# A change to a kernel

A Trainium2 kernel in Tile. Each change is traced through the code before it is run; then its result is given, and at the end why.

## The inputs

From the reference program:

~~~python
D_MODEL = 1024
BATCH = 1
SEQ = 1024
DEPTH = 1
DEC_BATCH = 8
DEC_SEQ = 4
PAST_LEN = 8192
PAGE_SIZE = 128
D_MIX = 2 * D_MODEL
S5_WIDTH = D_MIX // 4
S5_GROUP = 16
S5_GROUPS = S5_WIDTH // S5_GROUP
S5_STATE = 64
SSD_WIDTH = D_MIX - S5_WIDTH
SSD_HEAD_DIM = 64
SSD_HEADS = SSD_WIDTH // SSD_HEAD_DIM
SSD_GROUPS = 4
SSD_STATE = 128
SSD_CONV = 4
SSD_CHUNK = 128
SSD_XBC = SSD_WIDTH + 2 * SSD_GROUPS * SSD_STATE
IN_WIDTH = S5_WIDTH + SSD_WIDTH + SSD_XBC + SSD_HEADS
D_FF = ((8 * D_MODEL // 3 + 255) // 256) * 256
EPS = 1e-6
kernel_name = "hymba_s5_ssd_macaron_step"
_first_inputs = setup_inputs
_narrow_inputs = setup_inputs
~~~

The reference program's inputs, by name, type and shape:

~~~text
x_prompt: float32 [1, 1024, 1024]
x_sample: float32 [8, 4, 1024]
state_s5_re: float32 [1, 8, 32, 64]
state_s5_im: float32 [1, 8, 32, 64]
state_ssd: float32 [1, 8, 24, 64, 128]
state_conv: float32 [1, 8, 3, 2560]
ffn1_norm: float32 [1, 1024]
ffn1_w_gate: float32 [1, 1024, 2816]
ffn1_w_up: float32 [1, 1024, 2816]
ffn1_w_down: float32 [1, 2816, 1024]
mix_norm: float32 [1, 1024]
w_in: float32 [1, 1024, 4632]
s5_lambda_re: float32 [1, 32, 64]
s5_lambda_im: float32 [1, 32, 64]
s5_log_step: float32 [1, 32]
s5_b_re: float32 [1, 32, 64, 16]
s5_b_im: float32 [1, 32, 64, 16]
s5_c_re: float32 [1, 32, 16, 64]
s5_c_im: float32 [1, 32, 16, 64]
s5_d: float32 [1, 32, 16]
s5_w_glu: float32 [1, 512, 512]
s5_b_glu: float32 [1, 512]
ssd_conv_w: float32 [1, 4, 2560]
ssd_conv_b: float32 [1, 2560]
ssd_dt_bias: float32 [1, 24]
ssd_a_log: float32 [1, 24]
ssd_d: float32 [1, 24]
ssd_norm: float32 [1, 1536]
w_out: float32 [1, 2048, 1024]
ffn2_norm: float32 [1, 1024]
ffn2_w_gate: float32 [1, 1024, 2816]
ffn2_w_up: float32 [1, 1024, 2816]
ffn2_w_down: float32 [1, 2816, 1024]
final_norm: float32 [1024]
~~~

## The kernel

This version passes the check below. Parts that the changes do not touch are left out, as marked.

~~~python
from collections import deque
from contextlib import ExitStack
import numpy as np
import concourse.bass as bass
import concourse.tile as tile
from concourse import mybir
F32 = mybir.dt.float32
F32R = mybir.dt.float32r
I32 = mybir.dt.int32
AF = mybir.ActivationFunctionType
ALU = mybir.AluOpType
PSUM = bass.MemoryType.PSUM
DRAM = bass.MemoryType.DRAM
T = 1056
TP = 1024
BW = 352
BLOCKS = [(0, BW), (BW, BW), (2 * BW, BW)]
KD = 8
NH = 22
G4 = 4
NG5 = 32
NPAIR = 16
EPS = 1e-6
RND = 12582912.0
ADD, SUB, MUL = ALU.add, ALU.subtract, ALU.mult
class Slots:
    def __init__(self, pool, n, shape, dt, name):
        self.free = [pool.tile(shape, dt, name=f"{name}{i}") for i in range(n)]
    def get(self):
        return self.free.pop(0)
    def put(self, *t):
        self.free.extend(t)
class Build:
    def __init__(self, tc, a, o):
        self.tc, self.nc, self.a, self.o = tc, tc.nc, a, o
        self.bg = [deque(), deque()]
        self.since = [0, 0]
    def tt(self, out, x, y, op, eng=None):
        (eng or self.nc.vector).tensor_tensor(out, x, y, op=op)
    def ts(self, out, x, s1, op0, s2=None, op1=None, eng=None):
        e = eng or self.nc.vector
        if s2 is None:
            e.tensor_scalar(out, x, s1, None, op0=op0)
        else:
            e.tensor_scalar(out, x, s1, s2, op0=op0, op1=op1)
    def stt(self, out, x, s, y, op0, op1):
        self.nc.vector.scalar_tensor_tensor(out, x, s, y, op0=op0, op1=op1)
    def act(self, out, x, f, **k):
        self.nc.scalar.activation(out, x, f, **k)
    def cmul(self, outr, outi, ar, ai, br, bi, t1, t2):
        self.tt(t1, ai, bi, MUL)
        self.tt(t2, ar, br, MUL)
        self.tt(outr, t2, t1, SUB)
        self.tt(t1, ar, bi, MUL)
        self.tt(t2, ai, br, MUL)
        self.tt(outi, t1, t2, ADD)
    def later(self, gap, fn, q=0):
        self.bg[q].append((gap, fn))
    def tick(self):
        for q in range(2):
            self.since[q] += 1
            while self.bg[q] and self.since[q] >= self.bg[q][0][0]:
                _, fn = self.bg[q].popleft()
                self.since[q] = 0
                fn()
    def flush(self, q=0):
        while self.bg[q]:
            self.bg[q].popleft()[1]()
        self.since[q] = 0
    def bank(self):
        t = self.ring.popleft()
        self.ring.append(t)
        return t
    def abank(self):
        t = self.aring.popleft()
        self.aring.append(t)
        return t
# ... lines 78 to 99 left out
    def w_next(self):
        i = self.wi
        self.wi += 1
        self.w_pump()
        return i, self.wt[i]
    def w_done(self, i):
        self.wsp_free.put(*self.wt.pop(i))
    def dense(self, w, base, rhs, evac, kmajor=False, blocks=BLOCKS, M=128, step=None):
        nc = self.nc
        wh, wl = w
        K = len(rhs)
        step = M if step is None else step
        ps = {}
        def unit(k, b):
            c0, n = blocks[b]
            if k == 0:
                ps[b] = self.bank()
            p = ps[b][0:M, 0:n]
            kc = slice(base + k * step, base + k * step + M)
            xh, xl = rhs[k][0][:, c0:c0 + n], rhs[k][1][:, c0:c0 + n]
            nc.tensor.matmul(p, wh[:, kc], xh, start=(k == 0), stop=False)
            nc.tensor.matmul(p, wh[:, kc], xl, start=False, stop=False)
            nc.tensor.matmul(p, wl[:, kc], xh, start=False, stop=(k == K - 1))
            if k == K - 1:
                evac(b, c0, n, p)
            self.tick()
        if kmajor:
            for k in range(K):
                for b in range(len(blocks)):
                    unit(k, b)
        else:
            for b in range(len(blocks)):
                for k in range(K):
                    unit(k, b)
    def norm_tile(self, k, wcol, sq):
        x = self.x[k]
        hi, lo = self.xn[k]
        w = wcol[:, k:k + 1]
        self.act(hi, x, AF.Copy, scale=w)
        self.stt(lo, x, w, hi.bitcast(F32), MUL, SUB)
        if k == 0:
            self.act(self.acc, x, AF.Square)
        else:
            self.act(sq, x, AF.Square)
            self.tt(self.acc, self.acc, sq, ADD, self.nc.gpsimd)
    def rs_col(self, sums, n, y):
        nc = self.nc
        ps = self.abank()
        for c in range(9):
            m = min(128, T - c * 128)
            nc.tensor.matmul(ps[0:m, c:c + 1], sums[:, c * 128:c * 128 + m], self.ones[:, 0:1], start=True, stop=True)
        v, t = self.rv, self.rt
        nc.vector.memset(v, 1.0)
        self.ts(v[:, 0:8], ps[:, 0:8], 1.0 / n, MUL, EPS, ADD)
        self.ts(v[0:32, 8:9], ps[0:32, 8:9], 1.0 / n, MUL, EPS, ADD)
        self.act(t, v, AF.Sqrt)
        nc.vector.reciprocal(y, t)
        for _ in range(2):
            self.tt(t, y, y, MUL)
            self.tt(t, t, v, MUL)
            self.ts(t, t, -0.5, MUL, 1.5, ADD)
            self.tt(y, y, t, MUL)
    def rs_row(self, y, d):
        nc = self.nc
        ps = self.abank()
        nc.tensor.transpose(ps[0:9, 0:128], y, self.ident)
        nc.vector.tensor_copy(self.rr, ps[0:9, 0:128])
        nc.sync.dma_start(d, self.rr)
    def rs_load(self, d, dst):
        row = d.rearrange("a b -> (a b)")[0:T].rearrange("(o t) -> o t", o=1)
        self.nc.sync.dma_start(dst, row.broadcast_to([128, T]))
    def rs_steps(self, n, y, d, dst, gap0=14):
        self.later(gap0, lambda: self.rs_col(self.acc, n, y))
        self.later(3, lambda: self.rs_row(y, d))
        if dst is not None:
            self.later(0, lambda: self.rs_load(d, dst))
    def ffn(self, first, fin=None, last=None):
        nc = self.nc
        H = {}
        def gate_up(h):
            G = self.G
            i, w = self.w_next()
            def ev_gate(b, c0, n, p):
                c = slice(c0, c0 + n)
                g = self.tmp()
                self.tt(g[:, 0:n], p, self.rs[:, c], MUL)
                self.act(G[:, c], g[:, 0:n], AF.Silu)
                self.tt(G[:, c], G[:, c], self.rs[:, c], MUL, nc.gpsimd)
# ... lines 188 to 191 left out
            def ev_up(b, c0, n, p):
                c = slice(c0, c0 + n)
                g = self.tmp()
                self.tt(g[:, 0:n], p, G[:, c], MUL)
                self.act(hh[:, c], g[:, 0:n], AF.Copy)
                self.tt(hl[:, c], g[:, 0:n], hh[:, c].bitcast(F32), SUB)
# ... lines 198 to 206 left out
                    def ev(b, c0, n, p, m=m):
                        x = self.x[m][:, c0:c0 + n]
                        self.stt(x, p, 0.5, x, MUL, ADD)
# ... lines 210 to 224 left out
        else:
            down([NH - 2, NH - 1])
    def tmp(self):
        t = self.tb.popleft()
        self.tb.append(t)
        return t
    def ffn_pool(self, st):
        P = st.enter_context(self.tc.tile_pool(name="ffn", bufs=1))
        self.H = Slots(P, 6, [128, T], F32R, "h")
        self.G = P.tile([128, T], F32, name="G")
        self.sq = P.tile([128, T], F32, name="sq")
        return P
    def build(self):
        tc, nc, a, o = self.tc, self.nc, self.a, self.o
        with ExitStack() as st:
            st.enter_context(tc.manual_schedule())
            P = st.enter_context(tc.tile_pool(name="all", bufs=1))
            self.D = st.enter_context(tc.tile_pool(name="dram", bufs=1, space=DRAM))
            pp = st.enter_context(tc.tile_pool(name="pp", bufs=1, space=PSUM))
            banks = [pp.tile([128, 512], F32, name=f"b{i}") for i in range(8)]
            self.ring, self.aring = deque(banks[0:6]), deque(banks[6:8])
            self.banks = banks
            xn = Slots(P, 16, [128, T], F32R, "xn")
            self.xn = [(xn.get(), xn.get()) for _ in range(KD)]
            self.x = [P.tile([128, T], F32, name=f"x{k}") for k in range(KD)]
            self.rs = P.tile([128, T], F32, name="rs")
            self.acc = P.tile([128, T], F32, name="acc")
            self.wraw_free = Slots(P, 2, [128, 1024], F32, "wr")
            self.wsp_free = Slots(P, 6, [128, 1024], F32R, "ws")
            self.tb = deque([P.tile([128, 384], F32, name=f"tb{i}") for i in range(4)])
            self.ident = P.tile([128, 128], F32, name="ident")
            self.ones = P.tile([128, 128], F32, name="ones")
            self.nrm = P.tile([128, 4, 8], F32, name="nrm")
            self.rv, self.rt = P.tile([128, 9], F32, name="rv"), P.tile([128, 9], F32, name="rt")
            self.ry, self.rr = P.tile([128, 9], F32, name="ry"), P.tile([9, 128], F32, name="rr")
            self.rsd = [self.D.tile([9, 128], F32, name=f"rsd{i}") for i in range(7)]
            self.r8, self.a4 = P.tile([128, NPAIR], F32, name="r8"), P.tile([128, 2, NPAIR], F32, name="a4")
            self.wseq, self.wd, self.wp, self.wi, self.wraw, self.wt = self.weights(), 0, 0, 0, {}, {}
            nc.scalar.dma_start(self.nrm, a["nrm"])
            for k in range(KD):
                nc.scalar.dma_start(self.x[k], a["x"][:, k, :])
            nc.vector.memset(self.ones, 1.0)
            nc.gpsimd.affine_select(self.ident, self.ones, pattern=[[-1, 128]], compare_op=ALU.is_equal, fill=0.0,
                                    base=0, channel_multiplier=1)
            with ExitStack() as ph:
                F = self.ffn_pool(ph)
                self.w_pump()
                for k in range(KD):
                    self.norm_tile(k, self.nrm[:, 0], self.sq)
                self.rs_steps(1024, self.ry, self.rsd[0], self.rs)
                self.ffn(lambda: self.s5_prep(F), lambda m: self.norm_tile(m, self.nrm[:, 1], self.sq))
                self.flush()
            self.mixer()
            with ExitStack() as ph:
                self.ffn_pool(ph)
                self.rs_steps(1024, self.ry, self.rsd[6], self.rs)
                self.ffn(None, None, self.final)
    def final(self, rhs):
# ... lines 283 to 285 left out
        def finish(b):
# ... lines 287 to 289 left out
            nc.tensor.matmul(ps[:, 0:n], self.ones, self.acc[:, c], start=True, stop=True)
            v, y, t = self.acc[:, c], self.rs[:, c], self.tmp()[:, 0:n]
            self.ts(v, ps[:, 0:n], 1.0 / 1024, MUL, EPS, ADD)
            self.act(y, v, AF.Abs_reciprocal_sqrt)
# ... lines 294 to 298 left out
            for m in range(KD):
                x = self.x[m][:, c]
                self.tt(x, x, y, MUL, nc.gpsimd if m % 3 == 2 else nc.vector)
                nc.sync.dma_start(self.o["y"][:, m, c], x)
        for b in range(3):
# ... lines 304 to 306 left out
                def ev(_, c0, n, p, m=m):
                    x = self.x[m][:, c]
                    self.stt(x, p, 0.5, x, MUL, ADD)
                    t = self.acc[:, c] if m == 0 else self.tmp()[:, 0:n]
                    self.act(t, x, AF.Square)
                    if m:
                        self.tt(self.acc[:, c], self.acc[:, c], t, ADD, nc.gpsimd)
                    self.act(x, x, AF.Copy, scale=self.nrm[:, 3, m:m + 1])
# ... lines 315 to 323 left out
        def ffn(f):
            gu, dn = a["gu" + f], a["dn" + f]
            s = []
            for n in range(NH // 2):
                s += [gu[2 * n, 0], gu[2 * n, 1]]
                if n:
                    s += [dn[n - 1, 0], dn[n - 1, 1]]
                s += [gu[2 * n + 1, 0], gu[2 * n + 1, 1]]
            return s + [dn[NH // 2 - 1, 0], dn[NH // 2 - 1, 1]]
# ... lines 333 to 339 left out
    def s5_prep(self, F):
        nc, a, D = self.nc, self.a, self.D
        L = self.later
        f = lambda name, *s, dt=F32: F.tile([128, *s], dt, name=name)
# ... lines 344 to 346 left out
        dsk = F.tile([16, NG5], F32, name="dsk")
# ... lines 348 to 354 left out
        kt = F.tile([16, 4, 240], F32, name="kt")
        kd = F.tile([16, 4, 16], F32, name="kd")
        e8 = f("e8", 2, NPAIR)
        tab = f("tab", 2, 2, 128)
        self.dV = D.tile([128, NPAIR, 2, 128], F32, name="dV")
        self.dW = D.tile([128, NPAIR, 2, 128], F32, name="dW")
        self.dT = D.tile([128, NG5, 128], F32, name="dT")
        self.dTab = D.tile([128, NPAIR, 2, 128], F32, name="dTab")
        tt, ts, stt = self.tt, self.ts, self.stt
        V = {}
        def new():
            return tiny.popleft()
        def free(*t):
            tiny.extend(t)
# ... lines 369 to 383 left out
        self.i32 = f("i32", 16, dt=I32)
        def load():
            nc.sync.dma_start(par, a["s5p"])
            nc.sync.dma_start(dsk, a["s5d"])
            nc.gpsimd.memset(kt, 0.0)
        def mag():
            V["step"] = new()
            exp_(V["step"], lst)
            x, V["mag"] = new(), new()
            tt(x, lre, V["step"], MUL)
            exp_(V["mag"], x)
            free(x)
# ... lines 396 to 471 left out
        def coef():
# ... lines 473 to 489 left out
            R, I = (t[:, :, None].broadcast_to(sh) for t in (fr, fi))
# ... lines 491 to 508 left out
        def kern(sl):
# ... lines 510 to 520 left out
            sh = [16, 4, 16]
            tt(kd, self.ident[0:16, None, 0:16].broadcast_to(sh), dsk[:, 4 * sl:4 * sl + 4, None].broadcast_to(sh), MUL)
            tt(kt[:, :, 112:128], kt[:, :, 112:128], kd, ADD)
            for s in range(8):
                nc.sync.dma_start(self.dT[16 * s:16 * s + 16, 4 * sl:4 * sl + 4], kt[:, :, 16 * s:16 * s + 128])
        def doubleus(sl):
            s2 = slice(2 * sl, 2 * sl + 2)
            sh = [128, 2, 8, 16]
            v = lambda t: t[:, s2, None, :].broadcast_to(sh)
            aR, aI = (t[:, s2, 0:8, None].broadcast_to(sh) for t in (pwr, pwi))
            q = lambda t: t[:, 0:256].rearrange("p (g n h) -> p g n h", g=2, n=8)
            self.cmul(wr, wi, v(bbr), v(bbi), aR, aI, q(t1), q(t2))
        def turn(sl):
            ps = self.abank()
            for i in range(2):
                for j, t in enumerate((wr, wi)):
                    nc.tensor.transpose(ps[:, (2 * i + j) * 128:(2 * i + j + 1) * 128],
                                        t[:, i].rearrange("p n h -> p (n h)"), self.ident)
            self.act(we.rearrange("p i j c -> p (i j c)"), ps, AF.Copy)
            nc.sync.dma_start(self.dW[:, 2 * sl:2 * sl + 2], we)
        def table(sl, part):
# ... lines 542 to 546 left out
            for n in ((1, 2, 4, 8, 16), (32, 64))[part]:
                sh = [128, 2, n]
                u1, u2 = (t[:, 0:2 * n].rearrange("p (g n) -> p g n", n=n) for t in (t1, t2))
                bR, bI = (t[:, :, n - 1:n].broadcast_to(sh) for t in (c, s))
                self.cmul(c[:, :, n:2 * n], s[:, :, n:2 * n], c[:, :, 0:n], s[:, :, 0:n], bR, bI, u1, u2)
            if part == 1:
                u1, u2 = (t[:, 0:256].rearrange("p (g n) -> p g n", g=2) for t in (t1, t2))
                self.unit(c, s, u1, u2)
                nc.sync.dma_start(self.dTab[:, s2], tab)
        L(6, load)
        for fn in (mag, angle, quadrant, powers, coef):
            L(16, fn)
# ... lines 559 to 561 left out
            for part in range(2):
                L(12, lambda sl=sl, part=part: table(sl, part))
    def unit(self, c, s, u1, u2):
        self.tt(u1, c, c, MUL)
        self.tt(u2, s, s, MUL)
        self.tt(u1, u1, u2, ADD)
        self.ts(u1, u1, -0.5, MUL, 1.5, ADD)
        self.tt(c, c, u1, MUL)
        self.tt(s, s, u1, MUL)
    def mixer(self):
        tc, nc, a, o, D = self.tc, self.nc, self.a, self.o, self.D
        L = self.later
        self.ring, self.aring = deque(self.banks[0:4]), deque(self.banks[4:8])
        self.dU = D.tile([128, NG5, 144], F32, name="dU")
        self.dY = D.tile([512, 8, 136], F32, name="dY")
        self.dC = D.tile([4, 5, 128, T], F32, name="dC")
        self.dZ = D.tile([4, 3, 128, T], F32, name="dZ")
        self.dO = D.tile([4, 3, 128, T], F32, name="dO")
        self.dA = D.tile([9, 24, 128], F32, name="dA")
        with ExitStack() as st:
            M = st.enter_context(tc.tile_pool(name="m1", bufs=1))
            f = lambda name, *s: M.tile([128, *s], F32, name=name)
            self.raw, self.cacc, self.csm = f("raw", 1152), f("cacc", 1083), f("csm", 32)
            cw, cb_ = f("cw", 20, 4), f("cb", 20)
            self.hist = deque(f(f"hist{i}", 8, 3) for i in range(2))
            self.cst = deque(f(f"cst{i}", 9, 3) for i in range(2))
            self.bglu, self.wn, self.dcol = f("bglu", 4), f("wn", 12), f("dcol", 12)
            self.dt, self.acum, self.dtd = f("dt", 9, 24), f("acum", 9, 24), f("dtd", 9, 24)
            self.cd, self.cds = f("cd", 8, 24), f("cds", 8, 24)
            self.cmask = f("cmask", 128)
            self.smask = M.tile([32, 32], F32, name="smask")
            self.bmask = M.tile([96, 8], F32, name="bmask")
            for t, n in ((cw, "cw"), (cb_, "cb"), (self.bglu, "bglu"), (self.wn, "wn"), (self.dcol, "dcol")):
                nc.sync.dma_start(t, a[n])
            nc.gpsimd.memset(self.raw, 0.0)
            def xbc(g, j):
                ti = 5 * g + j
                i, w = self.w_next()
                raw, ca = self.raw, self.cacc
                rb = raw[:, 1027:1083].rearrange("p (b q) -> p b q", q=7)
                hist, cst = self.hist[0], self.cst[0]
                self.hist.rotate(1)
                self.cst.rotate(1)
                nc.sync.dma_start(hist, a["hist"][:, ti])
                def ev(b, c0, n, p):
                    m = min(n, TP - c0)
                    self.tt(raw[:, 3 + c0:3 + c0 + m], p[:, 0:m], self.rs[:, c0:c0 + m], MUL)
                    if m < n:
                        v = lambda t: t.rearrange("p (b q) -> p b q", q=4)
                        self.tt(rb[:, :, 3:7], v(p[:, m:n]), v(self.rs[:, TP:T]), MUL)
                        nc.gpsimd.tensor_copy(rb[:, :, 0:3], hist)
                self.dense(w, 0, self.xn, ev)
                self.w_done(i)
                self.act(ca[:, 0:1080], raw[:, 0:1080], AF.Identity, scale=cw[:, ti, 0:1], bias=cb_[:, ti:ti + 1])
                def tap(k):
                    self.stt(ca[:, 0:1080], raw[:, k:1080 + k], cw[:, ti, k:k + 1], ca[:, 0:1080], MUL, ADD)
                def state():
                    nc.gpsimd.tensor_copy(cst[:, 0], raw[:, 1024:1027])
                    nc.gpsimd.tensor_copy(cst[:, 1:9], rb[:, :, 4:7])
                def out():
                    self.act(ca[:, 0:TP], ca[:, 0:TP], AF.Silu)
                    self.act(self.csm.rearrange("p (b l) -> p b l", l=4),
                             ca[:, 1027:1083].rearrange("p (b q) -> p b q", q=7)[:, :, 0:4], AF.Silu)
                    nc.scalar.dma_start(self.dC[g, j, :, 0:TP], ca[:, 0:TP])
                    nc.scalar.dma_start(self.dC[g, j, :, TP:T], self.csm)
                    nc.scalar.dma_start(o["conv"][:, ti], cst)
                L(1, lambda: (tap(1), state()), 1)
                L(2, lambda: tap(2), 1)
                L(2, lambda: tap(3), 1)
                L(2, out, 1)
            def zed(g, j):
                i, w = self.w_next()
                def ev(b, c0, n, p):
                    t = self.tmp()[:, 0:n]
                    self.tt(t, p, self.rs[:, c0:c0 + n], MUL)
                    self.act(t, t, AF.Silu)
                    nc.scalar.dma_start(self.dZ[g, j, :, c0:c0 + n], t)
                self.dense(w, 0, self.xn, ev)
                self.w_done(i)
            def group(g):
                for j in range(5):
                    xbc(g, j)
                if g == 3:
                    self.flush(1)
                    for j, t in enumerate((self.raw[:, 0:T], self.cacc[:, 0:T])):
                        nc.sync.dma_start(t, self.dO[0, j])
                for j in range(3):
                    zed(g, j)
            with ExitStack() as s5:
                S = s5.enter_context(tc.tile_pool(name="s5", bufs=1))
                us = self.raw.rearrange("p (s c) -> p s c", s=8)
                self.rs_steps(1024, self.ry, self.rsd[1], self.rs)
                for ft in range(4):
                    i, w = self.w_next()
                    def ev(b, c0, n, p):
                        m = min(n, TP - c0)
                        v = lambda t: t.rearrange("p (j s) -> p s j", s=8)
                        self.tt(us[:, :, 8 + c0 // 8:8 + (c0 + m) // 8], v(p[:, 0:m]), v(self.rs[:, c0:c0 + m]), MUL)
                        if m < n:
                            v = lambda t: t.rearrange("p (b l) -> p l b", l=4)
                            self.tt(us[:, 0:4, 0:8], v(p[:, m:n]), v(self.rs[:, TP:T]), MUL)
                            nc.gpsimd.tensor_copy(us[:, 4:8, 136:144], us[:, 0:4, 0:8])
                    self.dense(w, 0, self.xn, ev, kmajor=(ft == 0))
                    self.w_done(i)
                    for s in range(8):
                        d = self.dU[(7 - s) * 16:(8 - s) * 16, 8 * ft:8 * ft + 8].rearrange("h g c -> g h c")
                        nc.sync.dma_start(d, us[:, s])
                i, w = self.w_next()
                dtT = self.cacc
                def ev(b, c0, n, p):
                    nc.vector.tensor_copy(dtT[0:24, c0:c0 + n], p)
                self.dense(w, 0, self.xn, ev, M=24)
                self.w_done(i)
                nc.gpsimd.memset(self.raw[:, 0:3], 0.0)
                self.ssd_prep(S, dtT)
                self.s5_steps(S)
                group(0)
                self.flush()
            with ExitStack() as sd:
                S = sd.enter_context(tc.tile_pool(name="ssd", bufs=1))
                self.ssd_tiles(S)
                for g in range(1, 4):
                    self.ssd_steps(g - 1)
                    group(g)
                self.ssd_steps(3)
                for fn in self.tail:
                    L(8, fn)
                self.mix_out()
    def ssd_prep(self, S, dtT):
        nc, a, L = self.nc, self.a, self.later
        f = lambda name, *s: S.tile([128, *s], F32, name=name)
# ... lines 693 to 695 left out
        bsame = S.tile([32, 32], F32, name="bsame")
        trib = S.tile([32, 32], F32, name="trib")
        lam = S.tile([32, 8, 24], F32, name="lam")
        big = S.tile([24, T], F32, name="acT")
        fl = lambda t: t.rearrange("p c h -> p (c h)")
        dt, acum, dtd = self.dt, self.acum, self.dtd
        def first():
            nc.sync.dma_start(row, a["dtrow"].broadcast_to([128, 48]))
            ge, g = ALU.is_ge, nc.gpsimd
            g.affine_select(tri, self.ones, pattern=[[1, 128]], compare_op=ge, fill=0.0, base=0, channel_multiplier=-1)
            self.ts(self.cmask, tri, -1.0, ADD, 1e30, MUL)
# ... lines 707 to 714 left out
        def turn():
# ... lines 716 to 720 left out
            self.tt(x[:, 0:8], ps[:, 0:192].rearrange("p (c h) -> p c h", h=24),
                    self.ry[:, 0:8, None].broadcast_to([128, 8, 24]), MUL)
            self.ts(x[0:32, 8], ps[0:32, 192:216], self.ry[0:32, 8:9], MUL)
            self.tt(x, x, row[:, None, 0:24].broadcast_to([128, 9, 24]), ADD)
            self.stt(fl(t), fl(x), -1.0, fl(x), MUL, ALU.max)
            self.act(e, t, AF.Exp, scale=-1.0)
# ... lines 727 to 762 left out
        def rows():
            ps = [self.abank() for _ in range(3)]
            for c in range(9):
                m = 32 if c == 8 else 128
                nc.tensor.transpose(ps[c // 4][0:24, (c % 4) * 128:(c % 4) * 128 + m], acum[0:m, c], self.ident[0:m, 0:m])
            for q in range(3):
                n = 32 if q == 2 else 512
                self.act(big[0:24, 512 * q:512 * q + n], ps[q][0:24, 0:n], AF.Copy)
            nc.sync.dma_start(self.dA[0:8].rearrange("c h l -> h c l"), big[0:24, 0:TP].rearrange("p (c l) -> p c l", l=128))
            nc.sync.dma_start(self.dA[8, :, 0:32], big[0:24, TP:T])
        for gap, fn in ((3, first), (4, turn), (6, plus), (24, sums), (12, rows)):
            L(gap, fn)
    def s5_steps(self, S):
        nc, L, a, o = self.nc, self.later, self.a, self.o
        f = lambda name, *s: S.tile([128, *s], F32, name=name)
        u, w5 = ([f(f"{n}{i}", *s) for i in range(2)] for n, s in (("u5", (4, 144)), ("w5", (2, 2, 128))))
        t5, v5, tb = f("t5", 4, 128), f("v5", 2, 2, 128), f("tb5", 2, 2, 128)
# ... lines 780 to 788 left out
        def load_in(sl):
            q = sl % 2
            nc.sync.dma_start(w5[q], self.dW[:, 2 * sl:2 * sl + 2])
            nc.sync.dma_start(u[q], self.dU[:, 4 * sl:4 * sl + 4])
        def load_turn(sl):
            nc.sync.dma_start(tb, self.dTab[:, 2 * sl:2 * sl + 2])
        def load_out(sl):
            nc.sync.dma_start(t5, self.dT[:, 4 * sl:4 * sl + 4])
            nc.sync.dma_start(v5, self.dV[:, 2 * sl:2 * sl + 2])
# ... lines 798 to 833 left out
        def out(sl):
            q = sl % 2
            ps = [self.abank(), self.abank()]
            for i in range(2):
                for e in range(2):
                    p = ps[e][:, 136 * i:136 * i + 136]
                    r = slice(64 * e, 64 * e + 64)
                    nc.tensor.matmul(p, t5[:, 2 * i + e], u[q][:, 2 * i + e, 0:136], start=True, stop=False)
                    nc.tensor.matmul(p, v5[r, i, 0], Sr[r, i], start=False, stop=False)
                    nc.tensor.matmul(p, v5[r, i, 1], Si[r, i], start=False, stop=True)
            for e in range(2):
                self.act(ysb.rearrange("p (i e) c -> p i e c", e=2)[:, :, e], ps[e][:, 0:272].rearrange("p (i c) -> p i c", i=2),
                         AF.Copy)
            for i in range(4):
                h = 64 * sl + 16 * i
                nc.scalar.dma_start(self.dY[h:h + 16].rearrange("h t c -> t h c"), ysb[:, i])
            if sl + 1 < 8:
                load_out(sl + 1)
            if sl + 2 < 8:
                load_in(sl + 2)
        def start():
            nc.sync.dma_start(s0, a["s0"])
            nc.gpsimd.memset(coef, 0.0)
            nc.gpsimd.memset(Sr[:, :, 8:9], 0.0)
            nc.gpsimd.memset(Si[:, :, 8:9], 0.0)
            load_in(0)
            load_in(1)
            load_turn(0)
            load_out(0)
        def fin():
            nc.sync.dma_start(o["s5p"], sp)
            sh = [128, NPAIR, 8]
            t1, t2 = (t.rearrange("p g c -> p (g c)")[:, 0:128].rearrange("p (g b) -> p g b", b=8) for t in (p1, p2))
            ar, ai = (self.a4[:, j, :, None].broadcast_to(sh) for j in range(2))
            for j, (x, y, op) in enumerate(((s0[:, 0], s0[:, 1], SUB), (s0[:, 1], s0[:, 0], ADD))):
                self.tt(t1, x, ar, MUL)
                self.tt(t2, y, ai, MUL)
                self.tt(t1, t1, t2, op)
                self.tt(sw[:, j], sw[:, j], t1, ADD)
            nc.sync.dma_start(o["s5s"], sw)
# ... lines 874 to 877 left out
            if sl:
                L(6, lambda sl=sl: out(sl - 1))
            if sl < 8:
                L(6, lambda sl=sl: rot(sl))
        L(2, fin)
    def ssd_tiles(self, S):
        f = lambda name, *s: S.tile([128, *s], F32, name=name)
        self.abc = f("abc", 6, 128)
        self.xb = deque(f(f"xb{i}", 5, 128) for i in range(3))
        self.zg = deque(f(f"zg{i}", 3, 128) for i in range(2))
        self.prod = deque((f(f"dec{i}", 6, 128), f(f"ce{i}", 6, 128), f(f"xd{i}", 384), f(f"xds{i}", 384), f(f"bt{i}", 128))
                          for i in range(2))
        self.hT, self.yf = f("hT", 384), f("yf", 3, 128)
        self.h0 = deque(f(f"h0{i}", 384) for i in range(3))
        self.ces, self.ys, self.xs, self.zs = f("ces", 6, 32), f("ys", 3, 32), f("xsm", 3, 32), f("zsm", 3, 32)
        self.bst = S.tile([96, 128], F32R, name="bst")
        self.bm = [S.tile([96, 128], F32R, name=f"bm{i}") for i in range(2)]
        self.xst = S.tile([96, 384], F32R, name="xst")
        self.tail = []
    def ssd_steps(self, g):
        nc, L, o = self.nc, self.later, self.o
        h6 = slice(6 * g, 6 * g + 6)
        cur = {}
        v6 = lambda t: t[:, 0:384].rearrange("p (r q) -> p r q", q=64)
        def load(c):
            n = 32 if c == 8 else 128
            cs = slice(128 * c, 128 * c + n)
            x = self.xb[0]
            self.xb.rotate(-1)
            nc.sync.dma_start(x[:, :, 0:n], self.dC[g, :, :, cs].rearrange("j p c -> p j c"))
            nc.sync.dma_start(self.abc[:, :, 0:n], self.dA[c:c + 1, h6, 0:n].broadcast_to([128, 6, n]))
            cur[c] = (x,)
        def load_z(c):
            n = 32 if c == 8 else 128
            z = self.zs if c == 8 else self.zg[0]
            if c < 8:
                self.zg.rotate(1)
            nc.sync.dma_start(z, self.dZ[g, :, :, 128 * c:128 * c + n].rearrange("j p c -> p j c"))
            cur["z", c] = z
        def stage_a(c):
            n = 32 if c == 8 else 128
            ab, xb = self.abc, cur[c][0]
            dec, ce, xd, xds, bt = prod = self.prod[0]
            self.prod.rotate(1)
            cur[c] += (prod,)
            Bm, Cm = xb[:, 0, 0:n], xb[:, 1, 0:n]
            mask = self.cmask if n == 128 else self.smask
            dec = dec[0:n, :, 0:n]
            for r in range(6):
                self.stt(dec[:, r], ab[0:n, r, 0:n], self.acum[0:n, c, 6 * g + r:6 * g + r + 1], mask, SUB, ALU.min)
            self.act(dec, dec, AF.Exp)
            ce = ce[:, :, 0:n] if n == 128 else self.ces
            self.act(ce, ab[:, :, 0:n], AF.Exp)
            p1, p2 = self.abank(), self.abank()
            nc.tensor.matmul(p2[0:n, 128:128 + n], Bm, Cm, start=True, stop=True)
            nc.tensor.transpose(p2[0:n, 0:128], Bm, self.ident)
            for j in range(3):
                nc.tensor.transpose(p1[0:n, 128 * j:128 * j + 128], xb[:, 2 + j, 0:n], self.ident)
            sh = [n, 6, 64]
            self.tt(v6(xd[0:n]), v6(p1[0:n]), self.dt[0:n, c, h6, None].broadcast_to(sh), MUL)
            self.tt(v6(xds[0:n]), v6(p1[0:n]), self.dtd[0:n, c, h6, None].broadcast_to(sh), MUL)
            self.tt(dec, dec, p2[0:n, None, 128:128 + n].broadcast_to([n, 6, n]), MUL)
            self.act(bt[0:n], p2[0:n, 0:128], AF.Copy)
            self.tt(ce, ce, xb[:, 1:2, 0:n].broadcast_to([128, 6, n]), MUL, nc.gpsimd)
            if c == 8:
                B, X = self.bst, self.xst
                b, x = bt[0:32], xds[0:32]
                self.act(B[0:32], b, AF.Copy)
                self.act(B[32:64], b, AF.Copy)
                self.tt(B[64:96], b, B[0:32].bitcast(F32), SUB)
                self.act(X[0:32], x, AF.Copy)
                self.act(X[64:96], x, AF.Copy)
                self.tt(X[32:64], x, X[0:32].bitcast(F32), SUB)
                nc.gpsimd.tensor_copy(self.xs, xb[:, 2:5, 0:n])
        def y_done(c, n, x, z, p3, s):
            cs = slice(128 * c, 128 * c + n)
            y = self.yf[:, :, 0:n]
            for j in range(3):
                self.stt(y[:, j], x[:, j], self.dcol[:, 3 * g + j:3 * g + j + 1], p3[:, j], MUL, ADD)
            self.tt(y, y, z, MUL)
            self.act(s, y, AF.Square)
            nc.scalar.dma_start(self.dO[g, :, :, cs].rearrange("j p c -> p j c"), y)
            self.tt(s[:, 0], s[:, 0], s[:, 1], ADD, nc.gpsimd)
            self.tt(self.acc[:, cs], s[:, 0], s[:, 2], ADD, nc.gpsimd)
        def stage_b(c):
            xb, (dec, ce, xd, xds, bt) = cur.pop(c)
            z = cur.pop(("z", c))
            p3, p4 = self.abank(), self.abank()
            for j in range(3):
                for off in range(2 if c else 1):
                    for e in range(2):
                        out = p3[64 * e:64 * e + 64, 128 * j:128 * j + 128]
                        r = 2 * j + e
                        lhs, rhs = ((xd, dec), (self.hT, ce))[off]
                        nc.tensor.matmul(out, lhs[:, 64 * r:64 * r + 64], rhs[:, r], start=(off == 0), stop=(off == 1 or c == 0))
            nc.tensor.matmul(p4[:, 0:384], bt, xds, start=True, stop=True)
            if c == 0:
                nc.vector.tensor_copy(self.hT, p4[:, 0:384])
            else:
                self.tt(v6(self.hT), v6(self.hT), self.cd[:, c, h6, None].broadcast_to([128, 6, 64]), MUL, nc.gpsimd)
                self.tt(self.hT, self.hT, p4[:, 0:384], ADD)
            y_done(c, 128, xb[:, 2:5], z, p3[:, 0:384].rearrange("p (j c) -> p j c", j=3), dec[:, 0:3])
            if c == 7:
                nc.sync.dma_start(o["ssdp"][g], self.hT)
        def sample_load(b):
            h0 = self.h0[0]
            self.h0.rotate(-1)
            nc.sync.dma_start(h0, self.a["h0"][g, :, b])
            cur["h", b] = h0
        def sample_b():
            _, (dec, ce, xd, xds, bt) = cur.pop(8)
            p3 = self.abank()
            for r in range(6):
                out = p3[64 * (r % 2):64 * (r % 2) + 64, 32 * (r // 2):32 * (r // 2) + 32]
                nc.tensor.matmul(out, xd[0:32, 64 * r:64 * r + 64], dec[0:32, r, 0:32], start=True, stop=True)
            nc.vector.tensor_copy(self.ys, p3[:, 0:96].rearrange("p (j c) -> p j c", j=3))
        def sample_m(b):
            self.ts(self.bm[b % 2], self.bst.bitcast(F32), self.bmask[:, b:b + 1], MUL)
        def sample_out(b):
            nc.scalar.dma_start(o["ssds"][g, :, b], cur.pop(("h", b)))
        def sample_h(b):
# ... lines 999 to 1001 left out
            if b + 2 < 8:
                sample_load(b + 2)
            for r in range(6):
                out = p[64 * (r % 2):64 * (r % 2) + 64, 384 + 4 * (r // 2):388 + 4 * (r // 2)]
                nc.tensor.matmul(out, h0[:, 64 * r:64 * r + 64], self.ces[:, r, 4 * b:4 * b + 4], start=True, stop=True)
            nc.tensor.matmul(p[:, 0:384], bm, self.xst, start=True, stop=True)
            self.tt(v6(h0), v6(h0), self.cds[:, b, h6, None].broadcast_to([128, 6, 64]), MUL, nc.gpsimd)
            y = self.ys[:, :, 4 * b:4 * b + 4]
            self.tt(y, y, p[:, 384:396].rearrange("p (j c) -> p j c", j=3), ADD)
            self.tt(h0, h0, p[:, 0:384], ADD)
            if b < 7:
                sample_m(b + 1)
        def sample_done():
            sample_out(7)
            y_done(8, 32, self.xs, self.zs, self.ys, self.xs)
        tail, self.tail = self.tail, [
            lambda: stage_b(7),
            lambda: self.rs_col(self.acc, 384, self.ry),
            lambda: self.rs_row(self.ry, self.rsd[2 + g]),
        ]
        L(1, lambda: (load(8), load_z(8)))
        for i in range(9):
            c = (i + 8) % 9
            L(6 if i else 12, lambda c=c: stage_a(c))
            if c != 7:
                L(0, lambda c=c: load((c + 1) % 9))
            if i == 0:
                for n, fn in enumerate(tail):
                    L(10 if n else 6, fn)
                L(0, lambda: (load_z(0), sample_load(0), sample_load(1), sample_m(0)))
            else:
                L(7, sample_b if i == 1 else lambda c=c: stage_b(c - 1))
                if c < 7:
                    L(0, lambda c=c: load_z(c + 1))
                L(6, lambda b=i - 1: sample_h(b))
        L(6, sample_done)
    def mix_out(self):
        nc = self.nc
        L = lambda gap, fn: self.later(gap, fn, 1)
        stage = [self.raw[:, 0:T], self.cacc[:, 0:T]]
        blocks = [(0, 384), (384, 384), (768, 288)]
        xn = self.xn
        R = {0: xn[0:3], "v": xn[3:7], "o5": [xn[7], *xn[0:3]], 1: xn[3:6], 2: xn[0:3], 3: xn[5:8]}
        def fetch(g, j, t):
            nc.sync.dma_start(t, self.dO[g, j])
        def split(g, j, t):
            hi, lo = R[g][j]
            w = self.wn[:, 3 * g + j:3 * g + j + 1]
            if g:
                self.tt(t, t, self.rs, MUL, nc.gpsimd)
            self.act(hi, t, AF.Copy, scale=w)
            self.stt(lo, t, w, hi.bitcast(F32), MUL, SUB)
        def load_steps(g, gap):
            L(gap, lambda: (self.rs_load(self.rsd[2 + g], self.rs), fetch(g, 0, stage[0]), fetch(g, 1, stage[1])))
            L(gap, lambda: (split(g, 0, stage[0]), fetch(g, 2, stage[0])))
            L(gap, lambda: split(g, 1, stage[1]))
            L(gap, lambda: split(g, 2, stage[0]))
        def vfetch(k, t):
            y = self.dY[128 * k:128 * k + 128]
            nc.sync.dma_start(t[:, 0:TP].rearrange("p (s c) -> p s c", s=8), y[:, :, 8:136])
            nc.sync.dma_start(t[:, TP:T].rearrange("p (s c) -> p s c", s=4), y[:, 0:4, 0:8])
        def vsplit(k, t):
            hi, lo = R["v"][k]
            self.act(t, t, AF.Gelu_apprx_tanh)
            self.act(hi, t, AF.Copy)
            self.tt(lo, t, hi.bitcast(F32), SUB)
        def glu():
            V, O5 = R["v"], R["o5"]
            for q in range(2):
                i, w = self.w_next()
                for mm in range(2):
                    m = 2 * q + mm
                    def ev(b, c0, n, p, m=m):
                        s, v = self.tmp(), self.tmp()
                        self.act(s[:, 0:n], p, AF.Sigmoid, bias=self.bglu[:, m:m + 1])
                        vh, vl = V[m]
                        self.tt(v[:, 0:n], vh[:, c0:c0 + n].bitcast(F32), vl[:, c0:c0 + n].bitcast(F32), ADD)
                        self.tt(s[:, 0:n], s[:, 0:n], v[:, 0:n], MUL)
                        e = min(n, TP - c0)
                        parts = [(s[:, 0:e].rearrange("p (s j) -> p s j", j=128),
                                  lambda t: t[:, 0:TP].rearrange("p (j s) -> p s j", s=8)[:, c0 // 128:(c0 + e) // 128])]
                        if e < n:
                            parts.append((s[:, e:n].rearrange("p (l b) -> p l b", b=8),
                                          lambda t: t[:, TP:T].rearrange("p (b l) -> p l b", l=4)))
                        hi, lo = O5[m]
                        for x, view in parts:
                            self.act(view(hi), x, AF.Copy)
                            self.tt(view(lo), x, view(hi).bitcast(F32), SUB)
                    self.dense(w, mm * 512, V, ev, blocks=blocks)
                self.w_done(i)
        def project(rhs, done=None, kmajor=False, scaled=False):
            K = len(rhs)
            for q in range(4):
                i, w = self.w_next()
                for mm in range(2):
                    m = 2 * q + mm
                    def ev(b, c0, n, p, m=m):
                        x = self.x[m][:, c0:c0 + n]
                        if scaled:
                            t = self.tmp()[:, 0:n]
                            self.tt(t, p, self.rs[:, c0:c0 + n], MUL)
                            self.tt(x, x, t, ADD, nc.gpsimd)
                        else:
                            self.tt(x, x, p, ADD)
                    self.dense(w, mm * K * 128, rhs, ev, kmajor=kmajor and m == 0)
                    if done:
                        done(m)
                self.w_done(i)
        split(0, 0, stage[0])
        self.rs_load(self.rsd[2], self.rs)
        fetch(0, 2, stage[0])
        split(0, 1, stage[1])
        split(0, 2, stage[0])
        for k in range(4):
            L(3 if k < 2 else 8, lambda k=k: vfetch(k, stage[k % 2]))
            if k:
                L(6, lambda k=k: vsplit(k - 1, stage[(k - 1) % 2]))
        L(8, lambda: vsplit(3, stage[1]))
        project(R[0], kmajor=True, scaled=True)
        self.flush(1)
        glu()
        load_steps(1, 12)
        project(R["o5"], kmajor=True)
        self.flush(1)
        load_steps(2, 12)
        project(R[1])
        self.flush(1)
        self.flush(0)
        load_steps(3, 12)
        project(R[2])
        self.flush(1)
        def done(m):
            if m < 5:
                self.norm_tile(m, self.nrm[:, 2], self.raw[:, 0:T])
        project(R[3], done)
        for m in range(5, 8):
            self.norm_tile(m, self.nrm[:, 2], self.raw[:, 0:T])
def _tiles(w, k):
    K, N = w.shape
    return w.reshape(k, 128, N // 128, 128).transpose(2, 1, 0, 3).reshape(N // 128, 128, K)
def _group(w, k, m):
    return w.reshape(k, 128, 8 // m, m, 128).transpose(2, 1, 3, 0, 4).reshape(8 // m, 128, m * k * 128)
def _cols(v):
    return v.reshape(-1, 128).T
# ... lines 1146 to 1189 left out
_OUTS = {"y": [128, 8, T], "s5p": [128, 2, 16], "s5s": [128, 2, 16, 8], "ssdp": [4, 128, 384], "ssds": [4, 128, 8, 384],
         "conv": [128, 20, 9, 3]}
def _unpack(r, ch):
    y = r["y"].transpose(1, 0, 2).reshape(1024, T).T
    unpair = lambda v: v.reshape(2, 64, 16, *v.shape[2:]).transpose(2, 0, 1, *range(3, v.ndim + 1)).reshape(32, 64, *v.shape[2:])
    p = [unpair(r["s5p"][:, j])[None, None] for j in range(2)]
    s = [unpair(r["s5s"][:, j]).transpose(2, 0, 1)[None] for j in range(2)]
    hp = r["ssdp"].transpose(0, 2, 1).reshape(1, 1, 24, 64, 128)
    hs = r["ssds"].transpose(2, 0, 3, 1).reshape(1, 8, 24, 64, 128)
    cp, cs = np.empty((3, 2560), np.float32), np.empty((8, 3, 2560), np.float32)
    cp[:, ch] = r["conv"][:, :, 0].transpose(2, 1, 0).reshape(3, 2560)
    cs[:, :, ch] = r["conv"][:, :, 1:].transpose(2, 3, 1, 0).reshape(8, 3, 2560)
    got = (y[0:1024].reshape(1, 1024, 1024), y[1024:].reshape(8, 4, 1024), *p, hp, cp[None, None], *s, hs, cs[None])
    return tuple(np.ascontiguousarray(g) for g in got)
def _trace(nc, arrays):
    ins = {k[3:]: nc.dram_tensor(k, v.shape, mybir.dt.from_np(v.dtype), kind="ExternalInput").ap() for k, v in arrays.items()}
    outs = {k: nc.dram_tensor("out_" + k, s, F32, kind="ExternalOutput").ap() for k, s in _OUTS.items()}
    with tile.TileContext(nc) as tc:
        Build(tc, ins, outs).build()
def kernel(**inputs):
    import concourse.bacc as bacc
    from concourse.bass_utils import run_bass_kernel_spmd
    arrays, ch = _pack(inputs)
    nc = bacc.Bacc("TRN2", target_bir_lowering=False, num_devices=1)
    _trace(nc, arrays)
    r = run_bass_kernel_spmd(nc, [arrays], core_ids=[0])
    return _unpack({k: r.results[0]["out_" + k] for k in _OUTS}, ch)
~~~

## The check

Each version is built for the chip and then run in the instruction-level simulator with its race detector on. The run must end, and the outputs must be finite and agree with the reference within bounds. A version can fail by a data race, a semaphore race, a deadlock, NaN or inf, wrong values, a read of memory that it has not written, or a refusal by the build. The simulator fills memory that was never written with NaN and refuses most reads of bytes that still belong to an earlier tile. Tile gives a tile its slot at its first write; tiles of one tag take their slots in the order in which the code first writes them, while other ready work may be reordered; a deadlock over slots is found when the kernel is built. The race detector takes semaphore waits and drains, with what follows from them, as order. Queue order serves between TensorE's matmuls and transposes, except in the row-tile case below; on another engine it does not order a compute instruction's write after an earlier compute instruction's read, whatever the distance. It also counts as data races, when nothing orders them, two engines on one PSUM bank and 32-partition quadrant, reads included; two matmuls from different row tiles of one tiling mode into one bank and quadrant; and two Pool instructions in which different Q7 cores both read or both write the same 16 partitions, the cores being counted from each operand's start partition. A wait on an engine's compute instruction covers its earlier compute instructions. Most reads of SBUF or PSUM bytes last written under another tensor's name are refused, padding included.

## Change 1, to the kernel above

~~~diff
--- before.py
+++ after.py
@@ -251,7 +251,7 @@
             self.acc = P.tile([128, T], F32, name="acc")
             self.wraw_free = Slots(P, 2, [128, 1024], F32, "wr")
             self.wsp_free = Slots(P, 6, [128, 1024], F32R, "ws")
-            self.tb = deque([P.tile([128, 384], F32, name=f"tb{i}") for i in range(4)])
+            self.tb = deque([P.tile([128, 384], F32, name=f"tb{i}") for i in range(3)])
             self.ident = P.tile([128, 128], F32, name="ident")
             self.ones = P.tile([128, 128], F32, name="ones")
             self.nrm = P.tile([128, 4, 8], F32, name="nrm")
@@ -571,7 +571,7 @@
     def mixer(self):
         tc, nc, a, o, D = self.tc, self.nc, self.a, self.o, self.D
         L = self.later
-        self.ring, self.aring = deque(self.banks[0:4]), deque(self.banks[4:8])
+        self.ring, self.aring = deque(self.banks[0:3]), deque(self.banks[3:8])
         self.dU = D.tile([128, NG5, 144], F32, name="dU")
         self.dY = D.tile([512, 8, 136], F32, name="dY")
         self.dC = D.tile([4, 5, 128, T], F32, name="dC")
@@ -610,6 +610,7 @@
                         v = lambda t: t.rearrange("p (b q) -> p b q", q=4)
                         self.tt(rb[:, :, 3:7], v(p[:, m:n]), v(self.rs[:, TP:T]), MUL)
                         nc.gpsimd.tensor_copy(rb[:, :, 0:3], hist)
+                        nc.gpsimd.memset(raw[:, 0:3], 0.0)
                 self.dense(w, 0, self.xn, ev)
                 self.w_done(i)
                 self.act(ca[:, 0:1080], raw[:, 0:1080], AF.Identity, scale=cw[:, ti, 0:1], bias=cb_[:, ti:ti + 1])
@@ -631,20 +632,18 @@
                 L(2, out, 1)
             def zed(g, j):
                 i, w = self.w_next()
+                t = (self.raw, self.cacc)[j % 2][:, 0:T]
                 def ev(b, c0, n, p):
-                    t = self.tmp()[:, 0:n]
-                    self.tt(t, p, self.rs[:, c0:c0 + n], MUL)
+                    self.tt(t[:, c0:c0 + n], p, self.rs[:, c0:c0 + n], MUL)
+                def out():
                     self.act(t, t, AF.Silu)
-                    nc.scalar.dma_start(self.dZ[g, j, :, c0:c0 + n], t)
+                    nc.scalar.dma_start(self.dZ[g, j], t)
                 self.dense(w, 0, self.xn, ev)
                 self.w_done(i)
+                L(2, out, 1)
             def group(g):
                 for j in range(5):
                     xbc(g, j)
-                if g == 3:
-                    self.flush(1)
-                    for j, t in enumerate((self.raw[:, 0:T], self.cacc[:, 0:T])):
-                        nc.sync.dma_start(t, self.dO[0, j])
                 for j in range(3):
                     zed(g, j)
             with ExitStack() as s5:
@@ -672,7 +671,6 @@
                     nc.vector.tensor_copy(dtT[0:24, c0:c0 + n], p)
                 self.dense(w, 0, self.xn, ev, M=24)
                 self.w_done(i)
-                nc.gpsimd.memset(self.raw[:, 0:3], 0.0)
                 self.ssd_prep(S, dtT)
                 self.s5_steps(S)
                 group(0)
@@ -887,7 +885,7 @@
         self.zg = deque(f(f"zg{i}", 3, 128) for i in range(2))
         self.prod = deque((f(f"dec{i}", 6, 128), f(f"ce{i}", 6, 128), f(f"xd{i}", 384), f(f"xds{i}", 384), f(f"bt{i}", 128))
                           for i in range(2))
-        self.hT, self.yf = f("hT", 384), f("yf", 3, 128)
+        self.hT, self.hS, self.yf = f("hT", 384), f("hS", 384), f("yf", 3, 128)
         self.h0 = deque(f(f"h0{i}", 384) for i in range(3))
         self.ces, self.ys, self.xs, self.zs = f("ces", 6, 32), f("ys", 3, 32), f("xsm", 3, 32), f("zsm", 3, 32)
         self.bst = S.tile([96, 128], F32R, name="bst")
@@ -974,8 +972,9 @@
             if c == 0:
                 nc.vector.tensor_copy(self.hT, p4[:, 0:384])
             else:
-                self.tt(v6(self.hT), v6(self.hT), self.cd[:, c, h6, None].broadcast_to([128, 6, 64]), MUL, nc.gpsimd)
-                self.tt(self.hT, self.hT, p4[:, 0:384], ADD)
+                self.tt(self.hT, self.hS, p4[:, 0:384], ADD)
+            if c < 7:
+                self.tt(v6(self.hS), v6(self.hT), self.cd[:, c + 1, h6, None].broadcast_to([128, 6, 64]), MUL, nc.gpsimd)
             y_done(c, 128, xb[:, 2:5], z, p3[:, 0:384].rearrange("p (j c) -> p j c", j=3), dec[:, 0:3])
             if c == 7:
                 nc.sync.dma_start(o["ssdp"][g], self.hT)
@@ -1019,7 +1018,7 @@
             lambda: self.rs_col(self.acc, 384, self.ry),
             lambda: self.rs_row(self.ry, self.rsd[2 + g]),
         ]
-        L(1, lambda: (load(8), load_z(8)))
+        L(1, lambda: load(8))
         for i in range(9):
             c = (i + 8) % 9
             L(6 if i else 12, lambda c=c: stage_a(c))
@@ -1028,7 +1027,7 @@
             if i == 0:
                 for n, fn in enumerate(tail):
                     L(10 if n else 6, fn)
-                L(0, lambda: (load_z(0), sample_load(0), sample_load(1), sample_m(0)))
+                L(0, lambda: (load_z(8), load_z(0), sample_load(0), sample_load(1), sample_m(0)))
             else:
                 L(7, sample_b if i == 1 else lambda c=c: stage_b(c - 1))
                 if c < 7:
@@ -1107,11 +1106,14 @@
                     if done:
                         done(m)
                 self.w_done(i)
-        split(0, 0, stage[0])
+        self.flush(1)
         self.rs_load(self.rsd[2], self.rs)
-        fetch(0, 2, stage[0])
-        split(0, 1, stage[1])
-        split(0, 2, stage[0])
+        fetch(0, 0, stage[1])
+        fetch(0, 1, stage[0])
+        split(0, 0, stage[1])
+        fetch(0, 2, stage[1])
+        split(0, 1, stage[0])
+        split(0, 2, stage[1])
         for k in range(4):
             L(3 if k < 2 else 8, lambda k=k: vfetch(k, stage[k % 2]))
             if k:
~~~

### Trace

1. The hunks in order.
- `self.tb`: 4 tiles become 3 of [128,384] F32.
- `mixer` rings: dense gets banks 0-2 (was 0-3), `aring` gets banks 3-7 (was 4-7).
- `xbc.ev`: adds a Pool memset of `raw[:, 0:3]`.
- `zed`: stages in `raw` or `cacc`, with a deferred Silu and one DMA to `dZ[g, j]` on queue 1.
- `group`: the g == 3 flush and the prefetch of `dO[0, 0..1]` go.
- The single memset of `raw[:, 0:3]` after the S5 part goes.
- `ssd_tiles`: a new tile `hS`, [128,384].
- `stage_b`: `hS` holds the decayed state, computed one chunk ahead.
- `ssd_steps`: `load_z(8)` moves from the first step to the step after the tail.
- `mix_out`: `flush(1)` first, three fetches, stages swapped.

2. Space. `tb` loses 384*4 = 1536 B per partition and `hS` adds 1536 B in the `ssd` pool. The ssd phase is unchanged in total, and every other phase shrinks. PSUM still has eight banks.

3. Three temporaries. Does any code hold more than three `tmp()` results? `glu.ev` takes `s, v` and finishes with both inside one call. `ev_gate`, `ev_up`, the scaled branch of `project` and `final.ev` take one each and consume it in the same call. `finish` shows one, and part of it is left out. A reused tile brings a tracked wait, not a lost value, unless a call holds four; no printed call does.

4. Three dense banks. `dense` with `kmajor` opens `ps[0]`, `ps[1]`, `ps[2]` at k = 0 and keeps them to k = K-1. `BLOCKS` and `blocks` in `mix_out` both have three entries, so exactly banks 0, 1, 2 are live. Nothing inside `self.tick()` takes from `ring` in the printed steps; they use `abank()`. With block-major order one bank is open at a time. The second `ffn` inherits this ring; its printed evacuations also finish per block. This fits with none to spare.

5. Five auxiliary banks. `stage_a` takes two, `stage_b` two, `rows` three, each evacuated in the same call. In S5 `out`, `ps[0]` gets K-row slice 0:64 and `ps[1]` gets 64:128; with five banks a given bank can see row tile 0 in one step and row tile 64 in a later one. Could two row tiles meet in one bank? Between the two uses lies the ACT copy `ps[e][:, 0:272]`, which waits for the earlier matmuls, and the later matmul waits for that copy, since same-bank accesses of two engines are serialized. The pair is ordered.

6. Conv left padding. `zed` j = 0 and j = 2 now overwrite `raw[:, 0:1056]`, including the zeros in columns 0-2, and the S5 part had filled them too. The next reader is `self.act(ca[:, 0:1080], raw[:, 0:1080], ...)` in `xbc`. Writers in that xbc: block 0 writes 3..354, block 1 355..706, block 2 (c0 = 704, m = 320 < 352) 707..1026; `rb` covers 1027..1082 through columns 3:7 and `hist` 0:3; the new memset runs in block 2 and covers 0..2. Every column read is fresh. The neighbouring Pool instructions, the `hist` copy and `state`'s copies, all start at partition 0, so each Q7 core keeps its own 16 partitions.

7. Does a pending tap of one xbc see the next writer's `raw`? Queue 1 after `xbc`: gaps 1, 2, 2, 2, so the steps fire at ticks 1, 3, 5, 7 of the next dense. The first evacuation there is in unit 8, before tick 8. All four are emitted first. This also holds for xbc(g,4) followed by zed(g,0), whose evacuation writes `raw`; `cacc` is first written by zed(g,1), long after xbc's `out`.

8. The deferred zed `out`. For zed(g,0), `since[1]` has grown from tick 7 to 24, so at tick 1 of zed(g,1) it is above 2 and `out` fires. Likewise zed(g,1) during zed(g,2), and zed(g,2) at tick 1 of the next xbc, ahead of its unit-8 write into `raw`. The Silu in place and the DMA on the scalar queue both read tracked tiles; later writes wait on the DMA. `t`, `g`, `j` are locals of each call, so the closure holds the right tile. `dZ[g, j]` and `t` are both [128,1056].

9. Is `dZ[g, 2]` written before it is loaded? After group(g), `ssd_steps(g)` is queued. `tick` serves queue 0 first, so the old `load_z(8)` at the first tick would have preceded the last `out`. Now `load(8)` fires first, touching only `dC` and `dA`; `stage_a(8)` needs 12 more ticks; `load_z(8)` follows it (g = 0, empty tail) or follows 26 more. The last `out` fires at tick 1. For g = 3, `mix_out` begins with `self.flush(1)` before any tick. The DRAM read comes after its write in code order and Tile gives it a wait.

10. `zs` itself. `load_z(8)` overwrites `zs`, last read by `sample_done` of the previous group, which is ahead of it in the same FIFO `bg[0]`. Its next reader is this group's `sample_done`, the last step. Moving the load within that span alters nothing read. A printed sum of 197 ticks for a group with a tail against 192 per `group` only makes steps spill later, not reorder.

11. State recurrence. Chunk 0: `hT = p4`, then `hS = hT * cd[1]`. Chunk 1: the matmuls read `hT` (state after chunk 0), then `hT = hS + p4`, then `hS = hT * cd[2]`. Chunk 4: `hT = hS + p4` with `hS = hT(3) * cd[4]`. Chunk 6 writes `hS` with `cd[7]`, the last index of the 8. Chunk 7 writes `hT`, skips `hS`, and stores. This equals the old `hT*cd[c] + p4`. `hS` is written at chunk 0 before chunk 1 reads it, in every group. Pool reads only SBUF. The DVE write of `hT` after a Pool read and a PE read is cross-engine and tracked.

12. `mix_out`. Removed was a flush that protected `raw` and `cacc` from taps; the new flush at the head emits the pending zed(3,2) `out`, whose DMA reads `raw`. Then `fetch(0, 0, stage[1])` uses `cacc`, `fetch(0, 1, stage[0])` uses `raw`. `split(0,0,stage[1])` precedes `fetch(0,2,stage[1])`; `split(0,1,stage[0])` and `split(0,2,stage[1])` match their fetches. `vfetch(0, stage[0])` comes through queue 1 afterwards. `rs_load` overwrites `rs` after the last zed evacuation. `dO[0]` was finished by `sample_done` of `ssd_steps(0)` (171 ticks, within group 1), and `rsd[2]` by the tail run in `ssd_steps(1)`, during group 2. The S5 steps were flushed before, so `dY` is complete.

13. Weighing. The riskiest new access is the deferred read of `raw` feeding `dZ[g, 2]`, closed by the 12-tick gap before `load_z(8)` and, for the last group, by `self.flush(1)`. Next is the three-bank kmajor dense, closed by three blocks. Unseen lines in `finish` and `down` leave a small doubt. No fault was found; the forecast is that the version passes.

Verdict before the run: it passes the check (chance of passing: 90 in 100).

### Result

The version passed the check.

## Why change 1 passed

A near version produced NaN or inf:

~~~text
NonfiniteError: dZ_6790 has 4096 nan elements, 33.33333333333333%
~~~

From that version to this one:

~~~diff
--- before.py
+++ after.py
@@ -1019,5 +1019,5 @@
             lambda: self.rs_row(self.ry, self.rsd[2 + g]),
         ]
-        L(1, lambda: (load(8), load_z(8)))
+        L(1, lambda: load(8))
         for i in range(9):
             c = (i + 8) % 9
@@ -1028,5 +1028,5 @@
                 for n, fn in enumerate(tail):
                     L(10 if n else 6, fn)
-                L(0, lambda: (load_z(0), sample_load(0), sample_load(1), sample_m(0)))
+                L(0, lambda: (load_z(8), load_z(0), sample_load(0), sample_load(1), sample_m(0)))
             else:
                 L(7, sample_b if i == 1 else lambda c=c: stage_b(c - 1))
~~~

The easiest place to break is the read of `dZ[g, 2]`. The new `zed` no longer stores to `dZ` inside `ev`. Its Silu and DMA wait in `L(2, out, 1)`, so after `zed(g, 2)` one `out` is still pending on queue 1 when `ssd_steps(g)` queues its loads on queue 0.

`tick` runs `for q in range(2)`, so at the first tick of the next dense a queue 0 entry of gap 1 is emitted before `out`. The near version had `load_z(8)` in that entry. It read columns 1024 to 1055 of `dZ[g]` for three j before j = 2 was stored. That is 128 * 32 = 4096 elements of 3 * 4096, exactly the message's 33.33%. Group 0 is likely the one reported. Tile can order a read only after a write emitted before it; here the write came later in the code.

In this version the gap 1 entry is only `load(8)`, which reads `dC` and `dA`. `load_z(8)` stands behind `stage_a(8)` with its gap of 12, and behind 26 more ticks of tail where there is one. `out` fires at tick 1, so its write comes first. For g = 3, `self.flush(1)` at the head of `mix_out` emits it before any tick. That the unwritten read is NaN is the simulator's rule.

The trace in hindsight. The forecast was right. Step 9 decided it: it found the queue order in `tick`, said that the old place of `load_z(8)` would precede the last `out`, and counted 12 and 26 ticks correctly. The near run confirms that reading.

Step 12 is false in "`dO[0]` was finished by `sample_done` of `ssd_steps(0)` (171 ticks, within group 1)". Columns 896 to 1023 are stored by `stage_b(7)`, which sits in `self.tail` and is queued by `ssd_steps(1)`, during group 2. That is still before `mix_out`, so its conclusion stands.

The sums 197, 171 and 192 recount correctly. The doubts of steps 3 and 13 about `finish` and `down`, whose lines are partly left out, are settled for the simulator by the pass; the chip was not run.

To carry over. When a store is moved into a deferred queue, find the first queued load of those bytes and compare the emission order of the two queues, tick by tick, including which queue is served first within one tick.
